# A change to a kernel

A Trainium2 kernel in Tile. Each change is traced through the code before it is run; then its result is given, and at the end why.

## The inputs

From the reference program:

~~~python
D_MODEL = 1024
BATCH = 1
SEQ = 256
DEPTH = 1
N_MEM = 256
NORM_EPS = 1e-6
NEG_INF = -1e30
MIX_WIDTH = D_MODEL
MOBA_WIDTH = MIX_WIDTH // 2
RET_WIDTH = MIX_WIDTH - MOBA_WIDTH
MOBA_HEAD_DIM = 64
MOBA_HEADS = MOBA_WIDTH // MOBA_HEAD_DIM
MOBA_BLOCK = 256
MOBA_TOPK = 3
MOBA_Q_BLOCK = 32
ROPE_THETA = 500000.0
ROPE_DIM = MOBA_HEAD_DIM // 4
RET_HEADS = 4
RET_V_DIM = RET_WIDTH // RET_HEADS
RET_QK_DIM = RET_V_DIM // 2
RET_CHUNK = 128
RET_THETA = 10000.0
CROSS_HEADS = 4
CROSS_HEAD_DIM = D_MODEL // CROSS_HEADS
D_FF = -(-8 * D_MODEL // (3 * 256)) * 256
W_MQ = MOBA_WIDTH
W_MK = MOBA_WIDTH
W_MV = MOBA_WIDTH
W_RQ = RET_HEADS * RET_QK_DIM
W_RK = RET_HEADS * RET_QK_DIM
W_RV = RET_WIDTH
W_RG = RET_WIDTH
IN_PROJ_WIDTH = W_MQ + W_MK + W_MV + W_RQ + W_RK + W_RV + W_RG
kernel_name = "hymba_moba_retnet_sandwich_layer"
_drawn_inputs = setup_inputs
def setup_inputs(seed: int = 0) -> dict:
    key = jax.random.key(seed)
    ks = jax.random.split(key, 16)
    def w(k, shape, fan_in):
        return jax.random.normal(k, shape, jnp.float32) * (fan_in ** -0.5)
    def gain(k):
        return 1.0 + 0.05 * jax.random.normal(k, (DEPTH, D_MODEL), jnp.float32)
    return {
        "x": jax.random.normal(ks[0], (BATCH, SEQ, D_MODEL), jnp.float32),
        "mem": jax.random.normal(ks[1], (BATCH, N_MEM, D_MODEL), jnp.float32),
        "g_pre_mix": gain(ks[2]),
        "w_in": w(ks[3], (DEPTH, D_MODEL, IN_PROJ_WIDTH), D_MODEL),
        "w_out": w(ks[4], (DEPTH, MIX_WIDTH, D_MODEL), MIX_WIDTH),
        "g_post_mix": gain(ks[5]),
        "g_pre_cross": gain(ks[6]),
        "g_mem": gain(ks[7]),
        "w_cq": w(ks[8], (DEPTH, D_MODEL, D_MODEL), D_MODEL),
        "w_ckv": w(ks[9], (DEPTH, D_MODEL, 2 * D_MODEL), D_MODEL),
        "w_co": w(ks[10], (DEPTH, D_MODEL, D_MODEL), D_MODEL),
        "g_post_cross": gain(ks[11]),
        "g_pre_ffn": gain(ks[12]),
        "w_gate_up": w(ks[13], (DEPTH, D_MODEL, 2 * D_FF), D_MODEL),
        "w_down": w(ks[14], (DEPTH, D_FF, D_MODEL), D_FF),
        "g_post_ffn": gain(ks[15]),
    }
def setup_inputs(seed=0):
    import zlib
    import numpy as np
    out = dict(_drawn_inputs(seed))
    spreads = {}
    factors = {}
    for name, (base, spread) in spreads.items():
        noise = np.random.default_rng([zlib.crc32(name.encode()), seed]).standard_normal(out[name].shape)
        drawn = base * np.exp(spread * noise) if base else spread * noise
        out[name] = __import__('jax').numpy.asarray(drawn.astype(out[name].dtype))
    for name, factor in factors.items():
        out[name] = (out[name] * factor).astype(out[name].dtype)
    return out
~~~

## The kernel

This version passes the check below. Parts that the changes do not touch are left out, as marked.

~~~python
from contextlib import ExitStack
import concourse.bass as bass
import concourse.tile as tile
from concourse import mybir
from concourse._compat import with_exitstack
F32 = mybir.dt.float32
F32R = mybir.dt.float32r
BF16 = mybir.dt.bfloat16
AF = mybir.ActivationFunctionType
ALU = mybir.AluOpType
AX = mybir.AxisListType
P = 128
D = 1024
EPS = 1e-6
MOBA_HEADS = 8
RET_HEADS = 4
CROSS_HEADS = 4
RING = 9
RAW = 6
FFN_Q = 64
HOMES = {1: ('kT', 'ret', 'qv', '21'), 2: ('qv', 'kT', 'ret', '21'), 3: ('qv', 'kT', 'ret', '21'), 4: ('kT', 'qv', 'ret', '12')}
SEVEN = tuple(HOMES)
ON_CHIP = (3, 4, 2, 1)
HOME_LOADS = "late-pool"
USE = 'r20 r21 d0 1:1 d1 1:2 1:5 d2 1:6 1:3 d3 1:7 d20 1:4 2:1 d21 2:2 d4 2:5 2:6 2:3 2:7 d5 2:4 3:1 3:2 d7 d9 d6 d8 3:5 3:6 3:3 3:7 d10 3:4 d11 d12 d13 d14 4:1 4:5 4:2 4:6 4:3 4:7 d15 4:4'.split()
SPLIT = 'r20 r21 d0 1:1 1:2 d1 1:5 d2 1:3 1:6 d3 1:7 1:4 d20 2:1 2:2 d4 d21 2:5 2:3 2:6 2:4 2:7 d5 3:2 3:1 d7 d6 d9 d8 3:5 3:3 3:6 3:4 3:7 d10 d12 d11 d14 d13 4:1 4:2 4:5 4:6 4:3 d15 4:7 4:4'.split()
DOWN_END = (16, 17, 18, 19)
FIRST_OUT = (0, 512, 768, 1024)
LAST_OUT = (0, 768, 1024)
ROW_TILES = tuple(int(what[1:]) for what in USE if what[0] == "r")
ROWS_AT = FFN_Q + 8
SEVEN_AT = ROWS_AT + 2 * len(ROW_TILES)
DOWN_AT = SEVEN_AT + 8 * len(SEVEN)
WAIT = {
    "cpb0": 2, "cpb1": 1, "cpv0": 7, "cpv1": 1, "cu0": 3, "cu1": 4, "ex_c0": 2, "ex_c1": 1, "ex_m00": 0,
    "ex_m10": 0, "ex_m11": 5, "f0_0": 8, "f0_1": 5, "g_add": 1, "g_silu": 5, "gate0": 3, "gate1": 6,
    "gp1": 5, "gp2": 0, "k_add": 0, "k_hl": 3, "lag": 2, "ret": 9, "low": 6, "mq": 0, "mb": 0, "mrow": 4, "ms": 21, "mst": 5,
    "nm_c0": 6, "nm_c1": 7, "nm_m00": 5, "nm_m10": 5, "nm_m11": 5, "pace": 58, "pv1": 2, "q_hl": 1, "ro0": 7,
    "ro1": 8, "rope_k0": 4, "rope_k1": 10, "rope_q0": 5, "rope_q1": 8, "rope_r0": 4, "rope_r1": 9, "rs": 0,
    "sc_c0": 0, "sc_c1": 0, "u0": 4, "u1": 3, "u2": 2, "u_add": 4, "u_mul": 4, "u_hl": 4, "xa_cross0": 0, "xa_cross1": 1,
    "xa_mix0": 8, "xa_mix1": 4, "near": 18, "now": 5, "sum": 3, "ts": 2, "ts0": 1, "ts1": 3, "s_silu": 4, "s_t0": 4, "s_mul": 1, "s_t1": 1, "xd": 4, "xh_cross0": 1, "xh_cross1": 1, "xh_mix0": 2, "xh_mix1": 2, "xn0": 2, "xn1": 2, "hold0": 1, "hold": 2, "hold_low": 3,
    "xs": 11, "fg0": 4, "fg1": 0, "xw_cross0": 4, "xw_cross1": 3, "xw_mix0": 4, "xw_mix1": 0,
}
WARM = 9
EARLY = 4
C_ID, C_MASK, C_MCOS, C_MSIN, C_RCOS, C_RSIN, C_DEC, C_END = 0, 128, 384, 416, 448, 576, 704, 1728
@with_exitstack
def tile_hybrid_layer(
    ctx: ExitStack,
    tc: tile.TileContext,
    gx: bass.AP,
    memT: bass.AP,
    x: bass.AP,
    mem: bass.AP,
# ... lines 55 to 58 left out
):
    nc = tc.nc
    ctx.enter_context(tc.manual_schedule())
    cpool = ctx.enter_context(tc.tile_pool(name="cpool", bufs=1))
    hlp = ctx.enter_context(tc.tile_pool(name="hlp", bufs=RING))
    rawp = ctx.enter_context(tc.tile_pool(name="rawp", bufs=RAW))
    stp = ctx.enter_context(tc.tile_pool(name="stp", bufs=1))
    t2k = ctx.enter_context(tc.tile_pool(name="t2k", bufs=7))
    p4 = ctx.enter_context(tc.tile_pool(name="p4", bufs=2))
    pt4 = ctx.enter_context(tc.tile_pool(name="pt4", bufs=3))
    actp = ctx.enter_context(tc.tile_pool(name="actp", bufs=1))
    sm = ctx.enter_context(tc.tile_pool(name="sm", bufs=12))
    psS = ctx.enter_context(tc.tile_pool(name="psS", bufs=1, space=bass.MemoryType.PSUM))
    psB = ctx.enter_context(tc.tile_pool(name="psB", bufs=3, space=bass.MemoryType.PSUM))
    psC = ctx.enter_context(tc.tile_pool(name="psC", bufs=1, space=bass.MemoryType.PSUM))
    def tok(t):
        return slice(t * P, (t + 1) * P)
    def tmp2k(name):
        return t2k.tile([P, 512], F32, tag="t2k", name=name)
    def small(name):
        return sm.tile([P, 8], F32, tag="sm", name=name)
    turn = [0]
    def accS(name, slot=None):
        if slot is None:
            slot = turn[0]
            turn[0] = (slot + 1) % 4
        return psS.tile([P, 512], F32, tag=f"S{slot}", name=name)
    def accB(name):
        return psB.tile([P, 512], F32, tag="B", name=name)
    def accC(name):
        return psC.tile([P, 4, P], F32, tag="C", name=name)
    cst = cpool.tile([P, C_DEC], F32, tag="cst", name="cst")
    xg = cpool.tile([P, 288], F32, tag="xg", name="xg")
    gp = xg[:, 0:32].rearrange("p (g k) -> p g k", g=4)
    x_sb = cpool.tile([P, 2, D], F32, tag="x", name="x_sb")
    junk = cpool.tile([P, D], BF16, tag="junk", name="junk")
    mhalf = cpool.tile([P, 8], F32, tag="mhalf", name="mhalf")
    ident = cst[:, C_ID:C_ID + P]
    mcos = cst[:, C_MCOS:C_MCOS + 32].rearrange("p (t d) -> p t d", t=2)
    msin = cst[:, C_MSIN:C_MSIN + 32].rearrange("p (t d) -> p t d", t=2)
    rcos = cst[:, C_RCOS:C_RCOS + 128].rearrange("p (t d) -> p t d", t=2)
    rsin = cst[:, C_RSIN:C_RSIN + 128].rearrange("p (t d) -> p t d", t=2)
    T = {}
    rstd = {}
    emitted = set()
    def need(*keys):
        missing = [k for k in keys if k not in emitted]
        assert not missing, missing
    def st_tile(name, tag):
        T[f"{name}_k"] = stp.tile([P, 8, 512], F32R, tag=tag, name=name)
        T[name] = T[f"{name}_k"].rearrange("p k (s m) -> p s k m", s=2)
    raws, hls = {}, {}
    items = [("w", q) for q in range(FFN_Q)]
    queue = []
    sums = {}
    def load_home(engine, g, home, part, w):
        if part == 0:
            sums[(g, home)] = actp.tile([P, 2, D], F32, tag=home, name=f"sum_{home}{g}")
        engine.dma_start(sums[(g, home)][:, part, :], weights[w])
    def load_weight():
        if not queue:
            return
        q = queue.pop(0)
        kind, w = items[q][:2]
        if kind == "w":
            raws[q] = rawp.tile([P, D], F32, tag="raw", name=f"raw{q}")
            nc.sync.dma_start(raws[q], weights[w])
        else:
            for key in firsts[q]:
                if key[:2] not in follows:
                    load_home(nc.sync, *key)
            load_weight()
    homes = {}
    ringed = []
    split_at = {}
    ret_kept = [1000, 1000]
    beside = {}
    firsts, follows, released = {}, {}, {}
    def free_home(q, i):
        if len(ringed) < RING or last_use[ringed[-RING]] + WAIT["lag"] <= i:
            return "hl"
        if q >= FFN_Q and ("oT", 7, 1) in emitted:
            for tag in ("qv", "kT", "ret") if q < FFN_Q + 8 else ("ret",) if not ret_kept[0] - WAIT["ret"] < q <= ret_kept[1] else ():
                if tag not in homes or last_use[homes[tag]] + WAIT["lag"] <= i:
                    return tag
        return None
    def split_weight(q, parts=1, home="hl"):
        kind = items[q][0]
        if kind == "w":
            raw = raws.pop(q)
        else:
            g, tag, part = items[q][2:5]
            raw = sums[(g, tag)][:, part, :]
        if home == "hl":
            ringed.append(q)
            h = hlp.tile([P, 2, D], F32R, tag="hl", name=f"hl{q}")
        else:
            homes[home] = q
            h = actp.tile([P, 2, D], F32R, tag=home, name=f"hl{q}")
        w = D // parts
        for i in range(parts):
            n = slice(i * w, (i + 1) * w)
            nc.scalar.activation(h[:, 0, n], raw[:, n], AF.Copy)
            nc.vector.tensor_tensor(out=h[:, 1, n], in0=raw[:, n], in1=h[:, 0, n].bitcast(F32), op=ALU.subtract)
        hls[q] = h
        split_at[q] = step_no[0]
        if kind != "w":
            plus, more = items[q][5:7]
            if plus is not None:
                nc.vector.tensor_tensor(out=raw, in0=raw, in1=sums[(g, plus)][:, part, :], op=ALU.add)
            if more is not None:
                nc.gpsimd.dma_start(raw, weights[more], accum_op=ALU.add)
            for key in released.get(q, ()):
                load_home(nc.gpsimd if HOME_LOADS == "late-pool" else nc.sync, *key)
        if kind == "w":
            load_weight()
    def inv_rms(key, ss0, ss1=None, n=1):
        v = small(f"v_{key}")
        if ss1 is None:
            nc.vector.tensor_scalar(v[:, :n], ss0, EPS, None, op0=ALU.add)
        else:
            nc.vector.tensor_scalar(v[:, :n], ss0, ss1, EPS, op0=ALU.add, op1=ALU.add)
        r = cpool.tile([P, 8], F32, tag=f"r_{key}", name=f"r_{key}")
        nc.gpsimd.tensor_tensor(out=r[:, :n], in0=v[:, :n], in1=mhalf[:, :n], op=ALU.pow)
        rstd[key] = r
        return r
    def mean_square(dst, src, n):
        nc.scalar.activation(junk[:, :n], src, AF.Square, scale=1.0 / 32.0, accum_out=dst)
    def gain_split(name, g, src, k):
        dst, cols = T[name], slice(0, 256)
        emitted.update(((name, k, 0), (name, k, 1)))
        nc.scalar.activation(dst[:, 0, k, cols], src, AF.Copy, scale=gp[:, g, k:k + 1])
        nc.vector.scalar_tensor_tensor(dst[:, 1, k, cols], src, gp[:, g, k:k + 1], dst[:, 0, k, cols].bitcast(F32),
                                       op0=ALU.mult, op1=ALU.subtract)
    def split4(name, k0, t, c, n=4):
        dst = T[name][:, 0] if name == "fT" else T[name]
        nc.scalar.activation(dst[:, 0, k0:k0 + n, tok(t)], c[:, :n, :], AF.Copy)
        nc.vector.tensor_tensor(out=dst[:, 1, k0:k0 + n, tok(t)], in0=c[:, :n, :],
                                in1=dst[:, 0, k0:k0 + n, tok(t)].bitcast(F32), op=ALU.subtract)
        emitted.update((name, k, t) for k in range(k0, k0 + n))
    def evac(dst, acc, r):
        nc.scalar.activation(dst, acc, AF.Copy, scale=r)
    def row_rms(key):
        T[f"R_{key}"] = cpool.tile([P, 256], F32, tag="R", name=f"R_{key}")
        c = accC(f"c_R_{key}")
        for t in range(2):
            nc.tensor.transpose(c[:, t, :], rstd[f"{key}{t}"][:, 0:1].to_broadcast([P, P]), ident)
        nc.scalar.activation(T[f"R_{key}"], c[:, 0:2, :].rearrange("p t k -> p (t k)"), AF.Copy)
    active = []
    step_no = [0]
    resumed = [0]
    def spawn(gen, wait=0):
        active.append([step_no[0] + wait, gen])
    def run_side():
        for item in list(active):
            while item[0] <= step_no[0]:
                resumed[0] += 1
                try:
                    item[0] = step_no[0] + next(item[1])
                except StopIteration:
                    active.remove(item)
                    break
# ... lines 221 to 240 left out
    def softmax_unit(key, n, keys, scale, fill, row=None, finish=None, after=None):
# ... lines 242 to 248 left out
        p = p4.tile([P, D], F32, tag="p4", name=f"p_{key}")
# ... lines 250 to 269 left out
        if finish is None:
            pt = pt4.tile([P, 8, P], F32, tag="pt4", name=f"ptT_{key}")
# ... lines 272 to 283 left out
    def masked_banks(t, g):
        keys = P * (t + 1)
        mask = cst[:, C_MASK + 256 - keys:C_MASK + 256]
        T[f"s_m{t}{g}"] = [accS(f"s_m{t}{g}{e}", e) for e in range(2)]
        wide = mask[:, None, :].to_broadcast([P, 512 // keys, keys])
        one, two = [s.rearrange("p (h k) -> p h k", k=keys) for s in T[f"s_m{t}{g}"]]
        nc.scalar.activation(one, wide, AF.Copy)
        nc.vector.tensor_copy(two, wide)
        yield 0
    def moba_unit(t, g, after=None):
# ... lines 294 to 310 left out
    def moba_units():
        yield from moba_unit(0, 0, masked_banks(1, 0))
        yield WAIT["u1"]
        yield from moba_unit(1, 0, masked_banks(1, 1))
        yield WAIT["u2"]
        yield from moba_unit(1, 1)
# ... lines 317 to 389 left out
        on = tmp2k(f"on{t}")
# ... lines 391 to 395 left out
    def ret_gate(t, acc):
        sg = tmp2k(f"rsg{t}")
        nc.scalar.activation(sg, acc, AF.Silu, scale=rstd[f"x{t}"][:, 0:1])
        on = T[f"ron{t}"]
        nc.vector.tensor_tensor(out=on, in0=on, in1=sg, op=ALU.mult)
        yield WAIT[f"gate{t}"]
        c = accC(f"c_ro{t}")
        for j in range(4):
            nc.tensor.transpose(c[:, j, :], on[:, j * P:(j + 1) * P], ident)
        split4("mixT", 4, t, c)
    posts = {}
    def load_gpost(i, wait=0):
        if wait:
            yield wait
        g = cpool.tile([P, D], F32, tag="gpost", name=f"gpost{i}")
        nc.sync.dma_start(g, gpost[i:i + 1, :].to_broadcast([P, D]))
        T["gpost"] = g
        yield 0
    def post_half(stage, t, half, acc):
        key = f"{stage}{t}"
        if key not in posts:
            posts[key] = (small(f"ss_{key}"), [None, None])
        ss, cg = posts[key]
        mean_square(ss[:, half:half + 1], acc, 512)
        cg[half] = tmp2k(f"cg_{key}{half}")
        nc.vector.tensor_tensor(out=cg[half], in0=acc, in1=T["gpost"][:, half * 512:(half + 1) * 512], op=ALU.mult)
    def post_add(stage, t):
        ss, cg = posts.pop(f"{stage}{t}")
        r = inv_rms(f"p_{stage}{t}", ss[:, 0:1], ss[:, 1:2])
        for half in range(2):
            xs = x_sb[:, t, half * 512:(half + 1) * 512]
            nc.vector.scalar_tensor_tensor(xs, cg[half], r[:, 0:1], xs, op0=ALU.mult, op1=ALU.add)
    def post_and_pre(stage, t, g, dst_name, key):
# ... lines 429 to 436 left out
        if stage == "cross":
            src = p4.tile([P, D], F32, tag="p4", name=f"xn{t}")
# ... lines 439 to 457 left out
    def tri(dst, a, b, start, stop):
        nc.tensor.matmul(dst, a[0], b[0], start=start, stop=False, skip_group_check=True)
        nc.tensor.matmul(dst, a[0], b[1], start=False, stop=False, skip_group_check=True)
        nc.tensor.matmul(dst, a[1], b[0], start=False, stop=stop, skip_group_check=True)
    def hi_lo(hi, lo, src):
        nc.scalar.activation(hi, src, AF.Copy)
        nc.vector.tensor_tensor(out=lo, in0=src, in1=hi.bitcast(F32), op=ALU.subtract)
    def half_tiles(name):
        return [pt4.tile([P, 4, 256], F32R, tag="pt4", name=f"{name}{i}") for i in range(2)]
    def cross_unit(t):
        def fill(s):
            qh, ql, kh, kl = T["cqh"], T["cql"], T["ckh"], T["ckl"]
            for h in range(4):
                for kk in range(2):
                    k = 2 * h + kk
                    tri(s[h // 2][:, (h % 2) * 256:(h % 2 + 1) * 256],
                        (qh[:, k, tok(t)], ql[k // 4][:, k % 4, tok(t)]), (kh[:, k, :], kl[:, k, :]), kk == 0, kk == 1)
                if h == 1:
                    yield WAIT[f"sc_c{t}"]
            emitted.add(f"cs{t}")
        def finish(b, src):
            if "pth" not in T:
                need("cs0", "cs1")
                T["pth"] = actp.tile([P, 8, 256], F32R, tag="ret", name="pth")
                T["ptl"] = half_tiles("ptl")
            hi_lo(T["pth"][:, 4 * b:4 * b + 4, tok(t)], T["ptl"][b][:, :, tok(t)], src)
            emitted.add(f"pc{t}{b}")
        return softmax_unit(f"c{t}", 4, 256, 0.0625, fill, rstd[f"x1{t}"], finish)
    def cross_pv(hp):
        need(f"pc0{hp}", f"pc1{hp}")
        for pair in range(2):
# ... lines 489 to 491 left out
            for i in range(2):
                n = slice((k0 + i) * P, (k0 + i + 1) * P)
                for mb in range(2):
                    tri(a[:, i, :], (T["cvh"][:, mb, n], T["cvl"][:, mb, n]),
                        (T["pth"][:, 2 * h + mb, :], T["ptl"][hp][:, 2 * pair + mb, :]), mb == 0, mb == 1)
            hi_lo(T["oT"][:, 0, k0:k0 + 2, :], T["oT"][:, 1, k0:k0 + 2, :], a)
            emitted.update(("oT", k0 + i, t) for i in range(2) for t in range(2))
            if pair == 0:
                yield WAIT[f"cpb{hp}"]
    def ffn_up(t, acc):
        f = tmp2k(f"f0_{t}")
        nc.vector.tensor_tensor(out=f, in0=acc, in1=T[f"sg0_{t}"], op=ALU.mult)
        yield WAIT[f"f0_{t}"]
        c = accC(f"c_f0_{t}")
        for i in range(4):
            nc.tensor.transpose(c[:, i, :], f[:, i * P:(i + 1) * P], ident)
        split4("fT", 0, t, c)
    def ffn_gate(t, acc):
        sg = tmp2k(f"sg0_{t}")
        nc.scalar.activation(sg, acc, AF.Silu)
        T[f"sg0_{t}"] = sg
        yield 0
    def ffn_gate_T(i, acc):
        buf = tmp2k(f"sg{i}")
        T[f"sg{i}"] = buf
        sg = buf[:, 0:256]
        nc.scalar.activation(sg, acc[:, 256:512], AF.Copy)
        yield WAIT["g_add"]
        nc.vector.tensor_tensor(out=sg, in0=acc[:, 0:256], in1=sg, op=ALU.add)
        yield WAIT["g_silu"]
        nc.scalar.activation(sg, sg, AF.Silu)
        emitted.add(f"sg{i}")
    def ffn_up_T(i, acc):
        buf = T.pop(f"sg{i}")
        f = buf[:, 256:512]
        nc.scalar.activation(f, acc[:, 256:512], AF.Copy)
        yield WAIT["u_add"]
        nc.vector.tensor_tensor(out=f, in0=acc[:, 0:256], in1=f, op=ALU.add)
        yield WAIT["u_mul"]
        need(f"sg{i}")
        nc.vector.tensor_tensor(out=f, in0=f, in1=buf[:, 0:256], op=ALU.mult)
        yield WAIT["u_hl"]
        if i == 20:
            T["f5"] = p4.tile([P, 2, 2, 256], F32R, tag="p4", name="f5")
        dst = T["f5"] if i >= 20 else T["fT"][:, (i // 4) % 2]
        hi_lo(dst[:, 0, i % 4, :], dst[:, 1, i % 4, :], f)
        emitted.update(("fT", i, t) for t in range(2))
        if i < 20:
            emitted.difference_update(("fT", i - 8, t) for t in range(2))
    def token_sums():
        T["comb"] = [(pt4 if i < 3 else p4).tile([P, 2, 4, P], F32R, tag="pt4" if i < 3 else "p4", name=f"comb{i}")
# ... lines 543 to 548 left out
            nc.vector.tensor_tensor(out=pair, in0=T["x2T"][:, 0, ks, :].bitcast(F32), in1=T["x2T"][:, 1, ks, :].bitcast(F32),
                                    op=ALU.add)
# ... lines 551 to 560 left out
    def token_operand(m, i):
        plain_k = {1: (2 * i, 0), 2: (2 * i + 1, 0), 4: (2 * i + 1, 1)}
        if m in plain_k:
            k, t = plain_k[m]
            return T["x2T"][:, 0, k, tok(t)], T["x2T"][:, 1, k, tok(t)]
        need(f"comb{i}")
        c = {7: 0, 5: 1, 6: 2, 3: 3}[m]
        return T["comb"][i][:, 0, c, :], T["comb"][i][:, 1, c, :]
    def f_store(g, t, f):
        c = accC(f"c_f{g}_{t}")
        for i in range(4):
            nc.tensor.transpose(c[:, i, :], f[:, i * P:(i + 1) * P], ident)
        dst = T["fT"][:, g % 2]
        nc.scalar.activation(dst[:, 0, :, tok(t)], c, AF.Copy)
        nc.vector.tensor_tensor(out=dst[:, 1, :, tok(t)], in0=c, in1=dst[:, 0, :, tok(t)].bitcast(F32), op=ALU.subtract)
        emitted.update(("fT", 4 * g + i, t) for i in range(4))
        emitted.difference_update(("fT", 4 * g - 8 + i, t) for i in range(4))
    parts = {}
    def seven_done(g, m, acc):
        if m in (1, 5, 6):
            parts[(g, m)] = tmp2k(f"s{m}_{g}")
            nc.scalar.activation(parts[(g, m)], acc, AF.Copy)
        elif m == 2:
            f = parts[(g, 1)]
            nc.vector.tensor_tensor(out=f, in0=acc, in1=f, op=ALU.add)
            yield WAIT["s_silu"]
            nc.scalar.activation(f, f, AF.Silu)
            emitted.add(("silu", g))
        elif m == 3:
            need(("silu", g))
            f = parts[(g, 6)]
            nc.vector.tensor_tensor(out=f, in0=acc, in1=f, op=ALU.subtract)
            nc.vector.tensor_tensor(out=f, in0=f, in1=parts[(g, 1)], op=ALU.mult)
            yield WAIT["s_t0"]
            f_store(g, 0, f)
        elif m == 7:
            nc.vector.tensor_tensor(out=parts[(g, 5)], in0=parts[(g, 5)], in1=acc, op=ALU.subtract)
        else:
            sg = tmp2k(f"sg1_{g}")
            nc.scalar.activation(sg, acc, AF.Silu)
            yield WAIT["s_mul"]
            nc.vector.tensor_tensor(out=sg, in0=parts[(g, 5)], in1=sg, op=ALU.mult)
            yield WAIT["s_t1"]
            f_store(g, 1, sg)
        yield 0
    def final(t, n):
        nc.sync.dma_start(out[tok(t), n], x_sb[:, t, n])
# ... lines 608 to 630 left out
    def out_done(c, t, acc):
        post_half("mix", t, c, acc)
        if c == 1:
            spawn(post_and_pre("mix", t, 1, "x1T", "x1"))
            if t == 1:
                spawn(load_gpost(1, WAIT["gp1"]))
    def k_done(i, acc):
        kf = tmp2k(f"kf{i}")[:, 0:256]
        nc.scalar.activation(kf, acc[:, 256:512], AF.Copy)
        yield WAIT["k_add"]
        nc.vector.tensor_tensor(out=kf, in0=acc[:, 0:256], in1=kf, op=ALU.add)
        nc.vector.tensor_tensor(out=kf, in0=kf, in1=T["R_mem"], op=ALU.mult)
        yield WAIT["k_hl"]
        hi_lo(T["ckh"][:, i, :], T["ckl"][:, i, :], kf)
    def cq_done(i, acc):
        qf = tmp2k(f"qf{i}")[:, 0:256]
        nc.scalar.activation(qf, acc[:, 256:512], AF.Copy)
        yield WAIT["k_add"]
        nc.vector.tensor_tensor(out=qf, in0=acc[:, 0:256], in1=qf, op=ALU.add)
        yield WAIT["k_hl"] if i < 7 else WAIT["q_hl"]
        hi_lo(T["cqh"][:, i, :], T["cql"][i // 4][:, i % 4, :], qf)
        emitted.add(f"cq{i}")
        if i == 7:
            need(*[f"cq{k}" for k in range(8)])
            for t in range(2):
                spawn(cross_unit(t), WAIT[f"cu{t}"])
    def v_done(c, t, acc):
        if "cvh" not in T:
            need("cs0", "cs1")
            T["cvh"] = actp.tile([P, 2, D], F32R, tag="kT", name="cvh")
            T["cvl"] = actp.tile([P, 2, D], F32R, tag="qv", name="cvl")
        n = slice(c * 512, (c + 1) * 512)
        r = rstd[f"mem{t}"][:, 0:1]
        evac(T["cvh"][:, t, n], acc, r)
        nc.vector.scalar_tensor_tensor(T["cvl"][:, t, n], acc, r, T["cvh"][:, t, n].bitcast(F32), op0=ALU.mult,
                                       op1=ALU.subtract)
        if t == 1:
            spawn(cross_pv(c), WAIT[f"cpv{c}"])
    def co_done(c, t, acc):
        post_half("cross", t, c, acc)
        if c == 1:
            spawn(post_and_pre("cross", t, 3, "x2T", "x2"))
            if t == 1:
                spawn(load_gpost(2, WAIT["gp2"]))
# ... lines 675 to 689 left out
    def last_done(a, b, src):
        if not ends:
            T["cg"] = p4.tile([P, D], F32, tag="p4", name="cg_ffn1")
# ... lines 693 to 708 left out
    nq = [0]
    def col_steps(order, tiles, done, st, skip=0):
        count, seen = {}, {}
        for c, _ in order:
            count[c] = count.get(c, 0) + 1
        base = nq[0]
        nq[0] += len(order)
        seqs = [(i, t) for ts in tiles for i in range(len(order)) for t in ts]
        for i, t in seqs:
            c, kp = order[i]
            s = seen.get((c, t), 0)
            seen[(c, t)] = s + 1
            if i < skip:
                continue
            steps.append(("col", base + i, t, st, kp, (c, t), s == 0, s + 1 == count[c], done))
    def row_steps(tiles, done, st):
        for i in tiles:
            for half in range(2):
                steps.append(("row", nq[0], half, st, i, done))
            nq[0] += 1
    def plain(chunks):
        return [(c, kp) for c in chunks for kp in range(4)]
    both = [(0, 1)]
    first_then = [(0,), (1,)]
    starts = {}
    def mark(name):
        starts[name] = len(steps)
# ... lines 736 to 746 left out
    for c in range(2):
        col_steps([(c, kp) for kp in (2, 3, 0, 1)], both, out_done, "mixT")
    mark("k")
    row_steps(range(8), k_done, "memT")
    mark("cq")
    row_steps(range(8), cq_done, "x1T")
    mark("v")
    col_steps(plain([0, 1]), both, v_done, "memT")
    mark("co")
    col_steps([(0, 0), (0, 1), (1, 0), (1, 1), (0, 2), (0, 3), (1, 2), (1, 3)], first_then, co_done, "oT")
    mark("ffn")
    def gu_first(c, t, acc):
        if c == 0:
            spawn(ffn_gate(t, acc), WAIT[f"fg{t}"])
        else:
            spawn(ffn_up(t, acc))
    def gu_done(i, acc):
        return ffn_up_T(i - 100, acc) if i >= 100 else ffn_gate_T(i, acc)
    col_steps(plain([0, 1]), first_then, gu_first, "x2T")
    items += [("w", q) for q in range(FFN_Q, FFN_Q + 8)]
    def add(q_item):
        items.append(q_item)
        return len(items) - 1
    def seven_items(g, w0):
        b = {"11": w0, "12": w0 + 2, "21": w0 + 4, "22": w0 + 6}
        one, two, three = HOMES[g][:3]
        held = HOMES[g][3] if three else None
        here = g in ON_CHIP
        plus = {1: three if held == "12" else None, 5: two if here else None, 6: three if held == "21" else None,
                3: three if held == "12" else None}
        more = {1: "12", 5: "22", 6: "21", 3: "12"}
        chain = {m: (kind, w, home, plus.get(m), None if plus.get(m) else more.get(m))
                 for m, kind, w, home in ((1, "first", "11", one), (3, "first", "22", two), (5, "sum", None, one),
                                          (6, "sum", None, one), (7, "sum", None, two), (4, "sum", None, one))}
        if held == "21":
            chain[2] = ("first", "21", three, None, None)
        if held == "12":
            for part in range(2):
                beside[(g, one, part)] = (three, b["12"] + part)
        made = {(2, part): ("w", b["21"] + part) for part in range(2)}
        for m, (kind, source, home, plus, more) in chain.items():
            for part in range(2):
                made[(m, part)] = (kind, b[source] + part if source else None, g, home, part, plus,
                                   None if more is None else b[more] + part, m)
        return made
    def seven_step(g, m, part, q):
        acc = {1: "X", 6: "X", 7: "X", 4: "X", 2: "Z", 5: "Y", 3: "Y"}[m]
        begin = part == 0 and m in (1, 2, 5)
        steps.append(("seven", q, g, m, part, acc, begin))
    place = {}
    made = {g: seven_items(g, SEVEN_AT + 8 * n) for n, g in enumerate(SEVEN)}
    for what in SPLIT + [f"d{k}" for k in DOWN_END]:
        if what[0] == "r":
            w = ROWS_AT + 2 * ROW_TILES.index(int(what[1:]))
            place[what] = [add(("w", w + up)) for up in range(2)]
        elif what[0] == "d":
            place[what] = add(("w", DOWN_AT + int(what[1:])))
        else:
            place[what] = [add(made[int(what[0])][(int(what[2]), part)]) for part in range(2)]
    for what in USE:
# ... lines 807 to 814 left out
        else:
            for part in range(2):
                seven_step(int(what[0]), int(what[2]), part, place[what][part])
    blocks = [(place[f"d{k}"], k) for k in DOWN_END]
    for q, k in blocks:
        steps.append(("down", q, 0, k // 4, k % 4, (0, 1)))
    for half, piece in ((1, (0, 256)), (0, (0, 512)), (1, (256, 512))):
        for q, k in blocks:
            steps.append(("down", q, 1, k // 4, k % 4, (half,), piece))
    NQ = len(items)
    kept = [q for q, item in enumerate(items) if item[0] != "w" and "ret" in (item[3], item[5])]
    if kept:
        ret_kept[:] = kept[0], kept[-1]
    loads, last_read = {}, {}
    for q, item in enumerate(items):
        if item[0] == "w":
            continue
        kind, w, g, home, part, plus = item[:6]
        if kind == "first":
            firsts[q] = [(g, home, part, w)]
            if (g, home, part) in beside:
                firsts[q].append((g, beside[(g, home, part)][0], part, beside[(g, home, part)][1]))
            for key in firsts[q]:
                loads.setdefault(key[:2], []).append(key)
# ... lines 839 to 847 left out
    last_use, first_use = {}, {}
    for i, s in enumerate(steps):
        last_use[s[1]] = i
# ... lines 851 to 854 left out
    after = {}
    for q, item in enumerate(items):
# ... lines 857 to 859 left out
    raws[0] = rawp.tile([P, D], F32, tag="raw", name="raw0")
    nc.scalar.dma_start(raws[0][:, 0:512], weights[0, :, 0:512])
    xr = [p4.tile([P, 4, 256], F32, tag="p4", name=f"xr{i}") for i in range(2)]
# ... lines 863 to 865 left out
    def one(n):
        return nc.const_aps.tensor(1.0, [P, n], BF16)
    for _ in range(WARM):
        nc.tensor.matmul(warm, one(P), one(512), start=True, stop=True)
    qv = actp.tile([P, 2048], F32, tag="qv", name="qv")
    T["qT"] = qv[:, 0:1024].rearrange("p (j m) -> p j m", j=4)
    T["mv"] = qv[:, 1024:2048].rearrange("p (t d) -> p t d", t=2)
    kr = actp.tile([P, 2048], F32, tag="kT", name="kr")
# ... lines 874 to 876 left out
    rvd = actp.tile([P, 2048], F32, tag="ret", name="rvd")
# ... lines 878 to 881 left out
    raws[1] = rawp.tile([P, D], F32, tag="raw", name="raw1")
    nc.sync.dma_start(xg, gx[:, 0:288])
    nc.sync.dma_start(raws[0][:, 512:1024], weights[0, :, 512:1024])
    nc.sync.dma_start(raws[1][:, 0:512], weights[1, :, 0:512])
    nc.sync.dma_start(raws[1][:, 512:1024], weights[1, :, 512:1024])
    nc.sync.dma_start(xr[0][:, 2:4, :], gx[:, 544:1056].rearrange("p (k m) -> p k m", k=2))
    queue[:] = [q for q in range(2, len(items)) if items[q][0] in ("w", "first")]
    load_weight()
    load_weight()
    nc.sync.dma_start(xr[1], gx[:, 1056:2080].rearrange("p (k m) -> p k m", k=4))
    load_weight()
    def x_split(*ks):
        for k in ks:
            gain_split("xT", 0, xr[k // 4][:, k % 4, :], k)
    def mem_stats():
        mn = []
        for t in range(2):
            m = pt4.tile([P, D], F32, tag="pt4", name=f"memn{t}")
# ... lines 900 to 910 left out
    def x_load():
        for t in range(2):
            nc.sync.dma_start(x_sb[:, t, :], x[tok(t), :])
        nc.sync.dma_start(cst[:, :C_DEC], consts[:, :C_DEC])
        yield 0
    def x_stats():
        for t in range(2):
            ss = small(f"ss_x{t}")
            mean_square(ss[:, 0:1], x_sb[:, t, :], D)
            inv_rms(f"x{t}", ss[:, 0:1])
        yield 0
    def mem_split():
        mr = [p4.tile([P, 4, 256], F32, tag="p4", name=f"mr{i}") for i in range(2)]
        for i in range(2):
            nc.sync.dma_start(mr[i], memT[:, 4 * i:4 * i + 4, :])
        yield 4
        st_tile("memT", "stA")
        for k in range(8):
            gain_split("memT", 2, mr[k // 4][:, k % 4, :], k)
            yield 1
    raw = raws.pop(0)
    hls[0] = hlp.tile([P, 2, D], F32R, tag="hl", name="hl0")
# ... lines 933 to 948 left out
    accs, downs = {}, {}
    for i, s in enumerate(steps):
# ... lines 951 to 953 left out
        if i == starts["k"]:
            st_tile("x1T", "stB")
            T["ckh"] = actp.tile([P, 8, 256], F32R, tag="kT", name="ckh")
            T["ckl"] = actp.tile([P, 8, 256], F32R, tag="qv", name="ckl")
        if i == starts["cq"]:
            T["cqh"] = actp.tile([P, 8, 256], F32R, tag="ret", name="cqh")
            T["cql"] = half_tiles("cql")
        if i == starts["v"]:
            st_tile("oT", "stB")
        if i == starts["co"]:
            st_tile("x2T", "stA")
        if i == starts["ffn"]:
            f = stp.tile([P, 2, 2, 4, 256], F32R, tag="stB", name="fT")
# ... lines 967 to 977 left out
        elif s[0] == "col":
# ... lines 979 to 983 left out
            for kk in range(2):
# ... lines 985 to 987 left out
                xl = T[st][:, 1, k, tok(t)]
                nc.tensor.matmul(acc, xh, h[:, 0, kk, :], start=(first and kk == 0), stop=False)
                nc.tensor.matmul(acc, xh, h[:, 1, kk, :], start=False, stop=False)
                nc.tensor.matmul(acc, xl, h[:, 0, kk, :], start=False, stop=(last and kk == 1))
            if last:
                del accs[key]
                done(key[0], t, acc)
        elif s[0] == "row":
            _, q, half, st, nt, done = s
            if half == 0:
                accs["row"] = accB(f"acc{i}")
            acc = accs["row"]
            if half == 0:
                need(*[(st, k, t) for k in range(8) for t in range(2)])
# ... lines 1002 to 1004 left out
            ops = [(k, 1) for k in wide] + [(k, 0) for k in narrow]
            if q % 2 and half == 0:
                ops = ops[2:] + ops[:2]
            for k, w in ops:
# ... lines 1009 to 1018 left out
        elif s[0] == "down":
            _, q, t, j, kk, halves = s[:6]
            c0, c1 = s[6] if len(s) > 6 else (0, 512)
            for half in halves:
# ... lines 1023 to 1033 left out
                bank = acc[:, c0:c1]
                nc.tensor.matmul(bank, fh, wh, start=first, stop=False, skip_group_check=True)
                nc.tensor.matmul(bank, fh, wl, start=False, stop=False, skip_group_check=True)
                nc.tensor.matmul(bank, fl, wh, start=False, stop=last, skip_group_check=True)
                if last and t:
                    last_done(half * 512 + c0, half * 512 + c1, bank)
                elif last:
                    down_done(half, acc)
        elif s[0] == "seven":
            _, q, g, m, part, name, begin = s
            if begin:
                accs[(g, name)] = accB(f"{name.lower()}{g}")
            acc = accs[(g, name)]
            h = hls[q].rearrange("p s (k n) -> p s k n", k=2)
            for kk in range(2):
                xh, xl = token_operand(m, 2 * part + kk)
                end = part == 1 and kk == 1
                for n, (a, w) in enumerate(((xh, 0), (xh, 1), (xl, 0))):
                    nc.tensor.matmul(acc, a, h[:, w, kk, :], start=begin and kk == 0 and n == 0, stop=end and n == 2,
                                     skip_group_check=True)
            if part == 1:
                spawn(seven_done(g, m, accs[(g, name)]))
        if i in opening:
            opening[i]()
        if i in late:
            spawn(late[i]())
        run_side()
        quiet = resumed[0] == 0
        resumed[0] = 0
        if pending_split:
            q = pending_split[0]
            paced = q <= 2 + WAIT["pace"] * 0.01 * i
            home = free_home(q, i)
            hold = 0 <= i - starts["ffn"] + WAIT["hold0"] < WAIT["hold"] and q - s[1] > WAIT["hold_low"]
            if q >= FFN_Q + 8:
                paced = q not in after or split_at[after[q]] + WAIT["sum"] <= i
                near = due[q] - i <= (WAIT["near"] if i - split_at[q - 1] >= 2 else WAIT["now"])
            else:
                near = q - s[1] <= WAIT["low"]
            if paced and home and not hold and (quiet or near):
                split_weight(pending_split.pop(0), 2 if q < 4 else 1, home)
    step_no[0] += 1000
    run_side()
    assert not active and not pending_split
def _layout(inputs):
    import numpy as np
    a = {k: np.asarray(v) for k, v in inputs.items()}
    def cols(w, c0, order, n=512):
        return [w[kp * 256:(kp + 1) * 256, c0:c0 + n].reshape(2, P, n).transpose(1, 0, 2).reshape(P, 2 * n)
                for kp in order]
    k4 = range(4)
    blocks = []
# ... lines 1086 to 1094 left out
    def rows(w, i):
        return [w[:, i * P:(i + 1) * P].reshape(8, P, P).transpose(1, 0, 2).reshape(P, D)]
# ... lines 1097 to 1102 left out
    for half in range(2):
        for c in range(2):
            blocks += cols(w_co, c * 512, (2 * half, 2 * half + 1))
    gu, dn = a["w_gate_up"][0], a["w_down"][0]
    ff = dn.shape[0]
    def gate_up(tiles):
        return [b for i in tiles for b in rows(gu, i) + rows(gu, ff // P + i)]
    def quarter(k_half, c0):
        ks = [2 * i + k_half for i in range(4)]
        return [np.concatenate([gu[k * P:(k + 1) * P, c0:c0 + 512] for k in ks[2 * b:2 * b + 2]], axis=1) for b in range(2)]
    def seven(j):
        return [b for k_half in range(2) for c0 in (512 * j, ff + 512 * j) for b in quarter(k_half, c0)]
    blocks += cols(gu, 0, k4) + cols(gu, ff, k4) + gate_up(ROW_TILES)
    for j in SEVEN:
        blocks += seven(j)
    blocks += [dn[k * P:(k + 1) * P] for k in range(ff // P)]
    weights = np.stack(blocks)
    def tiles_T(v):
        return np.ascontiguousarray(v[0].T.reshape(8, P, 256).transpose(1, 0, 2))
    gpre = np.stack([a["g_pre_mix"][0], a["g_pre_cross"][0], a["g_mem"][0], a["g_pre_ffn"][0]])
    gpre = np.ascontiguousarray(gpre.reshape(4, 8, P).transpose(2, 0, 1))
# ... lines 1124 to 1154 left out
def kernel(**inputs):
# ... lines 1156 to 1161 left out
    for name, v in _layout(inputs).items():
        arrays[f"in_{name}_dram"] = v
        args.append(nc.dram_tensor(f"in_{name}_dram", v.shape, _mybir.dt.from_np(v.dtype), kind="ExternalInput").ap())
    args.append(nc.dram_tensor("out_0_dram", (256, D), _mybir.dt.float32, kind="ExternalOutput").ap())
# ... lines 1166 to 1170 left out
~~~

## The check

Each version is built for the chip and then run in the instruction-level simulator with its race detector on. The run must end, and the outputs must be finite and agree with the reference within bounds. A version can fail by a data race, a semaphore race, a deadlock, NaN or inf, wrong values, a read of memory that it has not written, or a refusal by the build. The simulator fills memory that was never written with NaN and refuses most reads of bytes that still belong to an earlier tile. Tile gives a tile its slot at its first write; tiles of one tag take their slots in the order in which the code first writes them, while other ready work may be reordered; a deadlock over slots is found when the kernel is built. The race detector takes semaphore waits and drains, with what follows from them, as order. Queue order serves between TensorE's matmuls and transposes, except in the row-tile case below; on another engine it does not order a compute instruction's write after an earlier compute instruction's read, whatever the distance. It also counts as data races, when nothing orders them, two engines on one PSUM bank and 32-partition quadrant, reads included; two matmuls from different row tiles of one tiling mode into one bank and quadrant; and two Pool instructions in which different Q7 cores both read or both write the same 16 partitions, the cores being counted from each operand's start partition. A wait on an engine's compute instruction covers its earlier compute instructions. Most reads of SBUF or PSUM bytes last written under another tensor's name are refused, padding included.

## Change 1, to the kernel above

~~~diff
--- before.py
+++ after.py
@@ -18,17 +18,18 @@
 RING = 9
 RAW = 6
 FFN_Q = 64
-HOMES = {1: ('kT', 'ret', 'qv', '21'), 2: ('qv', 'kT', 'ret', '21'), 3: ('qv', 'kT', 'ret', '21'), 4: ('kT', 'qv', 'ret', '12')}
+HOMES = {0: ('kT', 'qv', None, ''), 1: ('ret', 'qv', None, ''), 2: ('qv', 'kT', 'ret', '21'), 3: ('qv', 'kT', 'ret', '21'), 4: ('kT', 'qv', 'ret', '12')}
 SEVEN = tuple(HOMES)
 ON_CHIP = (3, 4, 2, 1)
 HOME_LOADS = "late-pool"
-USE = 'r20 r21 d0 1:1 d1 1:2 1:5 d2 1:6 1:3 d3 1:7 d20 1:4 2:1 d21 2:2 d4 2:5 2:6 2:3 2:7 d5 2:4 3:1 3:2 d7 d9 d6 d8 3:5 3:6 3:3 3:7 d10 3:4 d11 d12 d13 d14 4:1 4:5 4:2 4:6 4:3 4:7 d15 4:4'.split()
-SPLIT = 'r20 r21 d0 1:1 1:2 d1 1:5 d2 1:3 1:6 d3 1:7 1:4 d20 2:1 2:2 d4 d21 2:5 2:3 2:6 2:4 2:7 d5 3:2 3:1 d7 d6 d9 d8 3:5 3:3 3:6 3:4 3:7 d10 d12 d11 d14 d13 4:1 4:2 4:5 4:6 4:3 d15 4:7 4:4'.split()
+USE = '0:1 1:1 0:2 1:2 r20 r21 0:5 0:6 0:3 0:7 0:4 1:5 d20 1:6 d0 1:3 d1 1:7 d2 1:4 d21 2:1 d3 2:2 d4 2:5 2:6 2:3 2:7 d5 2:4 3:1 d7 3:2 d9 d6 d8 3:5 3:6 3:3 3:7 d10 3:4 d11 d12 d13 d14 4:1 4:5 4:2 4:6 4:3 4:7 d15 4:4'.split()
+SPLIT = '0:1 1:1 0:2 1:2 r20 r21 0:5 0:6 0:3 0:7 0:4 1:5 d20 1:6 d0 1:3 d1 1:7 d2 1:4 d21 2:1 d3 2:2 d4 2:5 2:6 2:3 2:7 d5 2:4 3:1 d7 3:2 d9 d6 d8 3:5 3:6 3:3 3:7 d10 3:4 d11 d12 d13 d14 4:1 4:5 4:2 4:6 4:3 4:7 d15 4:4'.split()
+LEAD = 4
 DOWN_END = (16, 17, 18, 19)
 FIRST_OUT = (0, 512, 768, 1024)
 LAST_OUT = (0, 768, 1024)
 ROW_TILES = tuple(int(what[1:]) for what in USE if what[0] == "r")
-ROWS_AT = FFN_Q + 8
+ROWS_AT = FFN_Q
 SEVEN_AT = ROWS_AT + 2 * len(ROW_TILES)
 DOWN_AT = SEVEN_AT + 8 * len(SEVEN)
 WAIT = {
@@ -38,7 +39,7 @@
     "nm_c0": 6, "nm_c1": 7, "nm_m00": 5, "nm_m10": 5, "nm_m11": 5, "pace": 58, "pv1": 2, "q_hl": 1, "ro0": 7,
     "ro1": 8, "rope_k0": 4, "rope_k1": 10, "rope_q0": 5, "rope_q1": 8, "rope_r0": 4, "rope_r1": 9, "rs": 0,
     "sc_c0": 0, "sc_c1": 0, "u0": 4, "u1": 3, "u2": 2, "u_add": 4, "u_mul": 4, "u_hl": 4, "xa_cross0": 0, "xa_cross1": 1,
-    "xa_mix0": 8, "xa_mix1": 4, "near": 18, "now": 5, "sum": 3, "ts": 2, "ts0": 1, "ts1": 3, "s_silu": 4, "s_t0": 4, "s_mul": 1, "s_t1": 1, "xd": 4, "xh_cross0": 1, "xh_cross1": 1, "xh_mix0": 2, "xh_mix1": 2, "xn0": 2, "xn1": 2, "hold0": 1, "hold": 2, "hold_low": 3,
+    "xa_mix0": 8, "xa_mix1": 4, "near": 18, "now": 5, "sum": 3, "ts": 0, "ts0": 1, "ts1": 1, "s_silu": 4, "s_t0": 4, "s_mul": 1, "s_t1": 1, "xd": 4, "xh_cross0": 1, "xh_cross1": 1, "xh_mix0": 2, "xh_mix1": 2, "xn0": 2, "xn1": 2, "hold0": 1, "hold": 2, "hold_low": 3,
     "xs": 11, "fg0": 4, "fg1": 0, "xw_cross0": 4, "xw_cross1": 3, "xw_mix0": 4, "xw_mix1": 0,
 }
 WARM = 9
@@ -69,7 +70,7 @@
     actp = ctx.enter_context(tc.tile_pool(name="actp", bufs=1))
     sm = ctx.enter_context(tc.tile_pool(name="sm", bufs=12))
     psS = ctx.enter_context(tc.tile_pool(name="psS", bufs=1, space=bass.MemoryType.PSUM))
-    psB = ctx.enter_context(tc.tile_pool(name="psB", bufs=3, space=bass.MemoryType.PSUM))
+    psB = ctx.enter_context(tc.tile_pool(name="psB", bufs=1, space=bass.MemoryType.PSUM))
     psC = ctx.enter_context(tc.tile_pool(name="psC", bufs=1, space=bass.MemoryType.PSUM))
     def tok(t):
         return slice(t * P, (t + 1) * P)
@@ -77,14 +78,21 @@
         return t2k.tile([P, 512], F32, tag="t2k", name=name)
     def small(name):
         return sm.tile([P, 8], F32, tag="sm", name=name)
-    turn = [0]
+    turn = [0, 0]
     def accS(name, slot=None):
         if slot is None:
             slot = turn[0]
             turn[0] = (slot + 1) % 4
         return psS.tile([P, 512], F32, tag=f"S{slot}", name=name)
-    def accB(name):
-        return psB.tile([P, 512], F32, tag="B", name=name)
+    def accB(name, slot=None):
+        if slot is None:
+            slot = turn[1]
+            turn[1] = (slot + 1) % 3
+        return psB.tile([P, 512], F32, tag=f"B{slot}", name=name)
+    def home_bank(g, name):
+        if g == 0 and name != "Z":
+            return accS(f"{name.lower()}{g}", {"X": 2, "Y": 3}[name])
+        return accB(f"{name.lower()}{g}", {"X": 0, "Z": 1, "Y": 2}[name])
     def accC(name):
         return psC.tile([P, 4, P], F32, tag="C", name=name)
     cst = cpool.tile([P, C_DEC], F32, tag="cst", name="cst")
@@ -118,7 +126,8 @@
     def load_weight():
         if not queue:
             return
-        q = queue.pop(0)
+        free = ("oT", 7, 1) in emitted
+        q = queue.pop(next(n for n, q in enumerate(queue) if free or items[q][0] == "w"))
         kind, w = items[q][:2]
         if kind == "w":
             raws[q] = rawp.tile([P, D], F32, tag="raw", name=f"raw{q}")
@@ -131,15 +140,15 @@
     homes = {}
     ringed = []
     split_at = {}
-    ret_kept = [1000, 1000]
+    kept = {}
     beside = {}
     firsts, follows, released = {}, {}, {}
     def free_home(q, i):
         if len(ringed) < RING or last_use[ringed[-RING]] + WAIT["lag"] <= i:
             return "hl"
         if q >= FFN_Q and ("oT", 7, 1) in emitted:
-            for tag in ("qv", "kT", "ret") if q < FFN_Q + 8 else ("ret",) if not ret_kept[0] - WAIT["ret"] < q <= ret_kept[1] else ():
-                if tag not in homes or last_use[homes[tag]] + WAIT["lag"] <= i:
+            for tag, (a, b) in kept.items():
+                if not a - WAIT["ret"] < q <= b and (tag not in homes or last_use[homes[tag]] + WAIT["lag"] <= i):
                     return tag
         return None
     def split_weight(q, parts=1, home="hl"):
@@ -498,19 +507,6 @@
             emitted.update(("oT", k0 + i, t) for i in range(2) for t in range(2))
             if pair == 0:
                 yield WAIT[f"cpb{hp}"]
-    def ffn_up(t, acc):
-        f = tmp2k(f"f0_{t}")
-        nc.vector.tensor_tensor(out=f, in0=acc, in1=T[f"sg0_{t}"], op=ALU.mult)
-        yield WAIT[f"f0_{t}"]
-        c = accC(f"c_f0_{t}")
-        for i in range(4):
-            nc.tensor.transpose(c[:, i, :], f[:, i * P:(i + 1) * P], ident)
-        split4("fT", 0, t, c)
-    def ffn_gate(t, acc):
-        sg = tmp2k(f"sg0_{t}")
-        nc.scalar.activation(sg, acc, AF.Silu)
-        T[f"sg0_{t}"] = sg
-        yield 0
     def ffn_gate_T(i, acc):
         buf = tmp2k(f"sg{i}")
         T[f"sg{i}"] = buf
@@ -577,14 +573,15 @@
         emitted.difference_update(("fT", 4 * g - 8 + i, t) for i in range(4))
     parts = {}
     def seven_done(g, m, acc):
-        if m in (1, 5, 6):
+        if m == 1:
+            accs[(g, "Z")] = home_bank(g, "Z")
+            nc.scalar.activation(accs[(g, "Z")], acc, AF.Copy)
+        elif m in (5, 6):
             parts[(g, m)] = tmp2k(f"s{m}_{g}")
             nc.scalar.activation(parts[(g, m)], acc, AF.Copy)
         elif m == 2:
-            f = parts[(g, 1)]
-            nc.vector.tensor_tensor(out=f, in0=acc, in1=f, op=ALU.add)
-            yield WAIT["s_silu"]
-            nc.scalar.activation(f, f, AF.Silu)
+            parts[(g, 1)] = tmp2k(f"s1_{g}")
+            nc.scalar.activation(parts[(g, 1)], acc, AF.Silu)
             emitted.add(("silu", g))
         elif m == 3:
             need(("silu", g))
@@ -755,15 +752,8 @@
     mark("co")
     col_steps([(0, 0), (0, 1), (1, 0), (1, 1), (0, 2), (0, 3), (1, 2), (1, 3)], first_then, co_done, "oT")
     mark("ffn")
-    def gu_first(c, t, acc):
-        if c == 0:
-            spawn(ffn_gate(t, acc), WAIT[f"fg{t}"])
-        else:
-            spawn(ffn_up(t, acc))
     def gu_done(i, acc):
         return ffn_up_T(i - 100, acc) if i >= 100 else ffn_gate_T(i, acc)
-    col_steps(plain([0, 1]), first_then, gu_first, "x2T")
-    items += [("w", q) for q in range(FFN_Q, FFN_Q + 8)]
     def add(q_item):
         items.append(q_item)
         return len(items) - 1
@@ -791,7 +781,7 @@
         return made
     def seven_step(g, m, part, q):
         acc = {1: "X", 6: "X", 7: "X", 4: "X", 2: "Z", 5: "Y", 3: "Y"}[m]
-        begin = part == 0 and m in (1, 2, 5)
+        begin = part == 0 and m in (1, 5)
         steps.append(("seven", q, g, m, part, acc, begin))
     place = {}
     made = {g: seven_items(g, SEVEN_AT + 8 * n) for n, g in enumerate(SEVEN)}
@@ -822,9 +812,9 @@
         for q, k in blocks:
             steps.append(("down", q, 1, k // 4, k % 4, (half,), piece))
     NQ = len(items)
-    kept = [q for q, item in enumerate(items) if item[0] != "w" and "ret" in (item[3], item[5])]
-    if kept:
-        ret_kept[:] = kept[0], kept[-1]
+    for tag in ("qv", "kT", "ret"):
+        used = [q for q, item in enumerate(items) if item[0] != "w" and tag in (item[3], item[5])]
+        kept[tag] = used[0], used[-1]
     loads, last_read = {}, {}
     for q, item in enumerate(items):
         if item[0] == "w":
@@ -885,7 +875,8 @@
     nc.sync.dma_start(raws[1][:, 0:512], weights[1, :, 0:512])
     nc.sync.dma_start(raws[1][:, 512:1024], weights[1, :, 512:1024])
     nc.sync.dma_start(xr[0][:, 2:4, :], gx[:, 544:1056].rearrange("p (k m) -> p k m", k=2))
-    queue[:] = [q for q in range(2, len(items)) if items[q][0] in ("w", "first")]
+    queue[:] = sorted((q for q in range(2, len(items)) if items[q][0] in ("w", "first")),
+                      key=lambda q: q if items[q][0] == "w" else q - LEAD + 0.5)
     load_weight()
     load_weight()
     nc.sync.dma_start(xr[1], gx[:, 1056:2080].rearrange("p (k m) -> p k m", k=4))
@@ -1042,7 +1033,7 @@
         elif s[0] == "seven":
             _, q, g, m, part, name, begin = s
             if begin:
-                accs[(g, name)] = accB(f"{name.lower()}{g}")
+                accs[(g, name)] = home_bank(g, name)
             acc = accs[(g, name)]
             h = hls[q].rearrange("p s (k n) -> p s k n", k=2)
             for kk in range(2):
@@ -1065,7 +1056,7 @@
             paced = q <= 2 + WAIT["pace"] * 0.01 * i
             home = free_home(q, i)
             hold = 0 <= i - starts["ffn"] + WAIT["hold0"] < WAIT["hold"] and q - s[1] > WAIT["hold_low"]
-            if q >= FFN_Q + 8:
+            if q >= FFN_Q:
                 paced = q not in after or split_at[after[q]] + WAIT["sum"] <= i
                 near = due[q] - i <= (WAIT["near"] if i - split_at[q - 1] >= 2 else WAIT["now"])
             else:
@@ -1112,7 +1103,7 @@
         return [np.concatenate([gu[k * P:(k + 1) * P, c0:c0 + 512] for k in ks[2 * b:2 * b + 2]], axis=1) for b in range(2)]
     def seven(j):
         return [b for k_half in range(2) for c0 in (512 * j, ff + 512 * j) for b in quarter(k_half, c0)]
-    blocks += cols(gu, 0, k4) + cols(gu, ff, k4) + gate_up(ROW_TILES)
+    blocks += gate_up(ROW_TILES)
     for j in SEVEN:
         blocks += seven(j)
     blocks += [dn[k * P:(k + 1) * P] for k in range(ff // P)]
~~~

### Trace

1. The hunks in order.
   - Constants: `HOMES` gains group 0, and group 1 loses its third home. `USE` and `SPLIT` are rewritten, `LEAD` is new, and `ROWS_AT` drops by 8.
   - `WAIT`: "ts" becomes 0 and "ts1" becomes 1.
   - PSUM: `psB` goes from one tag of 3 buffers to tags B0, B1 and B2 of one buffer each. `home_bank` picks S2, S3 or a B tag.
   - `load_weight` skips home loads until oT is done. `kept` replaces `ret_kept`.
   - `ffn_up`, `ffn_gate`, `gu_first` and their eight weights go.
   - `seven_done` for m=1 copies X into a Z bank in PSUM. m=2 applies Silu straight from that bank.
   - `begin` no longer covers m=2. The queue is sorted, the seven step calls `home_bank`, the threshold becomes `FFN_Q`, and `_layout` drops the eight blocks.

2. Block indices. D_FF is 2816, which is 22 tiles of 128 and five groups of 512 plus two tiles. Groups 0 to 4 give tiles 0 to 19, and r20 and r21 give 20 and 21. `ROWS_AT` = 64, `SEVEN_AT` = 64 + 4 = 68, `DOWN_AT` = 68 + 40 = 108. `_layout` now stacks `gate_up(ROW_TILES)`, then 8 blocks per group, then 22 down blocks, in that order. In `USE` the downs are d0 to d15, d20 and d21, with d16 to d19 in `DOWN_END`. Indices agree.

3. Group 0 and group 1 items. With `three` None, `held` is None, so no `plus` and no `beside` entry arises for them, and chain[2] is not added. Item 2 is then a plain weight ("w"). Sums take their second term from `more`: "12" after m=1, "22" after 5, "21" after 6, "12" after 3, by Pool accumulating DMA from DRAM weights. Item 4 has no `more` left. Every `made[(m, part)]` for m = 1 to 7 exists. Closed.

4. `load_weight`: can `next(...)` run dry? Before oT is finished only "w" entries qualify. Rows, m=2 weights of groups 0 to 3 and the down blocks are all "w", so many remain in the queue. The call does not run out early. Whether all home loads precede their splits depends on lines 839 to 859, partly left out. No fault shows.

5. PSUM space. S0 to S3 take four banks, B0 to B2 three, and C one, at 2 KiB each: eight of eight. `accB` without a slot rotates 0, 1, 2, which matches the earlier three-buffer rotation. The total fits.

6. Bank map. `home_bank(0, "X")` gives S2 and `(0, "Y")` gives S3. `(0, "Z")` falls past the test `if g == 0 and name != "Z"` and gives `accB("z0", 1)`, tag B1. For g=1, X is B0, Z is B1 and Y is B2. So z0 and z1 share one tag with one buffer. Do their lifetimes overlap?

7. First trips. `USE` starts '0:1 1:1 0:2 1:2'.
   - 0:1, parts 0 and 1: six matmuls per part into x0 in S2. After part 1, `spawn(seven_done(0, 1, ...))` with wait 0, and `run_side()` in the same step runs it. `accs[(0, "Z")] = home_bank(0, "Z")`, then `nc.scalar.activation(accs[(g, "Z")], acc, AF.Copy)`. This is z0's first write, and it takes B1.
   - 1:1, parts 0 and 1: matmuls into x1 in B0. After part 1, `seven_done(1, 1)` runs in that same step. It makes z1 on tag B1 and emits the ScalarE Copy into it, z1's first write.
   - 0:2: `begin` is False, so `acc = accs[(0, "Z")]`, which is z0. Its twelve matmuls are emitted now, after z1's first write. Then `nc.scalar.activation(parts[(0, 1)], acc, AF.Silu)` reads z0, also after it.
   - 1:2: matmuls onto z1, then its Silu.

8. What z1's write needs. B1 has one buffer. z1 gets its slot at its first write, and that requires z0 to be released. A tile is released only after all its accessors, and z0's last accessor is the Silu of 0:2, on ScalarE. That Silu comes after z1's Copy in the ScalarE stream. The kernel opens `tc.manual_schedule()`, and the place of the side work in each engine's stream comes from the steps and the `WAIT` counts, so the streams are taken in the order the code emits them. On ScalarE, Copy to z1 waits for the release of z0, and the Silu that releases z0 stands behind that Copy in a queue which the Trainium skill states to be strict FIFO. The wait closes on itself.

9. Could something undo the cycle? A Copy to z1 emitted behind the Silu of 0:2 would, but spawn's default wait is 0 and m=1 has no yield before its write. A second buffer would, but `bufs=1`. An order 0:2 before 1:1 would, but `USE` has it the other way. If the builder moved ready work around, the Copy to z1 could sink behind the Silu: 0:2 needs its weight splits on ScalarE and VectorE, and nothing there reads z1. So the cycle depends on the ScalarE order being kept, which `manual_schedule` indicates, though its code is not printed.

10. Later groups. For g=2, `2:1 d3 2:2` has no other group's Z between. z1 is finished at 1:2, well before. Groups 3 and 4 are likewise sequential, and only the opening pair collides.

11. Seeded accumulation. m=2 adds onto data that ScalarE wrote. The Trainium skill's PSUM page says engine writes leave the written bits alone, so the add holds only where earlier matmuls left B1's bits set. Later groups inherit bits from prior uses of B1. For z0, cross_pv's two halves of `a`, each with its own start, may have cleared columns 0:256 if `a` lies in a B bank. Those lines (489 to 491) are left out, so this stays a possible wrong-value fault. It would only appear at run time, after the build.

12. Operands of the new instructions. ScalarE Copy from PSUM to PSUM in fp32 is legal, and Silu from PSUM into an SBUF tmp2k tile also is. `parts[(g, 1)]` is written at m=2 and read at m=3, after `need(("silu", g))`. The removed `sg0_` and `f0_` names have no remaining printed readers, and `fT` rows 0 to 3 are now written by `f_store(0, ...)`.

13. Weighing. The collision of z0 and z1 on B1 is met at build time, at the first two FFN groups, and comes before any run-time matter such as the written bits. The forecast is a slot deadlock reported by the build, with wrong values as the lesser alternative should the ScalarE order be relaxed.

Verdict before the run: it deadlocks (chance of passing: 9 in 100).

### Result

The version deadlocked.

~~~text
DeadlockException: Deadlock detected!
Tile z1_2218 (needed by I-2219, InstActivation from kernel.py::578) is waiting for a slot of tag 'B1' of pool 'psB' (bufs=1); all of that tag's slots are held by z0_2191.
Tile raw91_2237 (needed by I-2238, InstDMACopy from kernel.py::134) is waiting for a slot of tag 'raw' of pool 'rawp' (bufs=6); all of that tag's slots are held by raw71_1929, raw72_1999, raw73_2152, raw74_2196, raw75_2208, raw88_2226.
If the tiles on a line above must be live at the same time, raise bufs= for their tag or give some of them another tag.
  line 1157, in kernel: with _tile.TileContext(nc) as tc:
~~~

## Trying a fix

Steps 6 to 8 found it: `z1_2218` waits in I-2219 for B1, held by `z0_2191`; `raw91_2237` is likely knock-on. `z0` needs another bank with set bits (step 11). The same slip: `r20` and `r21` rotate through B0, held by `x1` until 1:4.

~~~diff
--- before.py
+++ after.py
@@ -91,6 +91,6 @@
         return psB.tile([P, 512], F32, tag=f"B{slot}", name=name)
     def home_bank(g, name):
-        if g == 0 and name != "Z":
-            return accS(f"{name.lower()}{g}", {"X": 2, "Y": 3}[name])
+        if g == 0:
+            return accS(f"{name.lower()}{g}", {"X": 2, "Z": 1, "Y": 3}[name])
         return accB(f"{name.lower()}{g}", {"X": 0, "Z": 1, "Y": 2}[name])
     def accC(name):
@@ -576,4 +576,5 @@
         if m == 1:
             accs[(g, "Z")] = home_bank(g, "Z")
+            nc.tensor.matmul(accs[(g, "Z")], one(P), one(512), start=True, stop=True, skip_group_check=True)
             nc.scalar.activation(accs[(g, "Z")], acc, AF.Copy)
         elif m in (5, 6):
@@ -987,5 +988,5 @@
             _, q, half, st, nt, done = s
             if half == 0:
-                accs["row"] = accB(f"acc{i}")
+                accs["row"] = accB(f"acc{i}", 1 + q % 2 if q >= FFN_Q else None)
             acc = accs["row"]
             if half == 0:
~~~

`z0` in S1 and `z1` in B1 can live together, and S1 is likely free while `z0` lives. The late rows alternate between B1 and B2, clear of `x1` in B0. The matmul of ones sets every written bit before the Copy replaces its data, so m=2 adds. Eight banks stay eight. The left-out down and col lines may use S1 otherwise, and two row banks may wait on `u_add`; a pass is likelier than not. Chance of passing: 66 in 100.

The patched version passed the check.

The run confirms the three hunks together; none was tested alone, and nothing ran on a chip. Moving `z0` to S1 removes the reported wait, since `z0` and `z1` no longer share a tag. That the late rows would have blocked on B0 rests partly on left-out lines 807 to 814. No run shows that S1 or B1 lacked set bits, so the matmul of ones may be more than needed: each group's Copy now waits for it. The late rows give up the three-bank rotation.

## Why change 1 failed

By the stated check, a tile takes its slot at its first write, and tiles of one tag are first written in code order. With one buffer, a tile's last use must therefore not wait, directly or through other instructions, for the next tile's first write; here both stand on ScalarE's in-order queue.

Before the change, m=1 was copied to SBUF by `tmp2k`, the groups did not interleave, and one tag "B" gave any of three slots.

On a chip. The build stops while the instructions are being ordered, so no program exists and nothing reaches a chip.

The trace in hindsight. The forecast was right; steps 7 and 8 decided it.

Step 3, "no `plus` and no `beside` entry arises for them": `ON_CHIP` holds 1, so group 1 has plus[5] = 'qv', an on-chip add rather than a DMA of "22".

Step 4, "m=2 weights of groups 0 to 3": groups 2 and 3 hold '21', so theirs are "first"; the plain ones are those of 0, 1 and 4.

Step 5, "matches the earlier three-buffer rotation": one tag with three slots became three one-slot tags.

Step 10, "only the opening pair collides": by the printed `accB` call a late row accumulator would also meet x1 on B0; no run showed that block alone.

Step 9's doubt about reordering is settled by the deadlock. Step 11 stays open: it rests on left-out lines, and the patched version sets the written bits itself.

To carry over. When a pool tag of several buffers is split into fixed one-buffer tags, list each tag's tiles in code order and check that no tile's last use stands behind the next tile's first write on an in-order queue, or depends on it through other instructions, including tiles taken by rotation.
